# A change to a kernel

A Trainium2 kernel in raw Bass. Each change is traced through the code before it is run; then its result is given, and at the end why.

## The inputs

From the reference program:

~~~python
D_MODEL = 1024
BATCH = 1
SEQ = 256
DEPTH = 1
PLE_DIM = 256
HEAD_DIM = 64
D_MIX = D_MODEL
SB_HEADS = D_MIX // 2 // HEAD_DIM
RET_HEADS = D_MIX // 2 // HEAD_DIM
SB_WIDTH = SB_HEADS * HEAD_DIM
RET_WIDTH = RET_HEADS * HEAD_DIM
D_IN = 3 * SB_WIDTH + 4 * RET_WIDTH
Q_BLOCK = 128
RET_CHUNK = 128
ROPE_BASE = 10000.0
N_EXPERTS = 32
TOP_K = 4
D_EXPERT = D_MODEL
SWIGLU_LIMIT = 7.0
SWIGLU_ALPHA = 1.702
MOE_BLOCK = 128
EPS = 1e-6
GRID_W = 64
N_Q_HEADS = 8
N_KV_HEADS = 2
Q_PER_KV = N_Q_HEADS // N_KV_HEADS
ATTN_WIDTH = N_Q_HEADS * HEAD_DIM
KV_WIDTH = N_KV_HEADS * HEAD_DIM
ROPE_THETA = 10000.0
AXIAL_DIM = HEAD_DIM // 2
SSD_D_INNER = D_MODEL
SSD_HEADDIM = 64
SSD_HEADS = SSD_D_INNER // SSD_HEADDIM
SSD_GROUPS = 2
SSD_HEADS_PER_GROUP = SSD_HEADS // SSD_GROUPS
SSD_STATE = 128
CONV_K = 5
CHUNK = 128
CONV_CH = SSD_D_INNER + 2 * SSD_GROUPS * SSD_STATE
N_BRANCH = 2
D_FF = ((8 * D_MODEL // 3 + 255) // 256) * 256
D_IN_PROJ = sum(IN_SPLITS)
def setup_inputs(seed=0):
    out = dict(first_inputs(seed))
    for name, value in second_inputs(seed + 1).items():
        if name != "x":
            out[name + "_2"] = value
    return out
def setup_inputs(seed=0):
    import zlib
    import numpy as np
    out = dict(_drawn_inputs(seed))
    spreads = {}
    factors = {'sb_q_gain': 2.984,
     'b_up_gate': 4.549,
     'b_down': 5.169,
     'g_ple_norm': 8.0,
     'q_norm_2': 8.0,
     'k_norm_2': 8.0,
     'conv_b_2': 2.752}
    for name, (base, spread) in spreads.items():
        noise = np.random.default_rng([zlib.crc32(name.encode()), seed]).standard_normal(out[name].shape)
        drawn = base * np.exp(spread * noise) if base else spread * noise
        out[name] = __import__('jax').numpy.asarray(drawn.astype(out[name].dtype))
    for name, factor in factors.items():
        out[name] = (out[name] * factor).astype(out[name].dtype)
    return out
~~~

## The kernel

This version passes the check below. Parts that the changes do not touch are left out, as marked.

~~~python
from contextlib import ExitStack
import numpy as np
import concourse.bass as bass
from concourse import mybir
F32 = mybir.dt.float32
F32R = mybir.dt.float32r
I32 = mybir.dt.int32
U32 = mybir.dt.uint32
ALU = mybir.AluOpType
ACT = mybir.ActivationFunctionType
AX = mybir.AxisListType
P = 128
T = 256
NTB = T // P
D = 1024
KC = D // P
HD = 64
NH = 8
NSEG = 7
SEG_ORDER = (3, 4, 0, 1, 2, 5, 6)
E = 32
TOPK = 4
CAP = 64
PASSES = T // CAP
GROUP = 4
# ... lines 26 to 30 left out
SLOT = 2048
RING = 12
RAW = 8
BUF = 4
EXPERT_SLOT = (4, 6, 0, 2, 8, 10)
UPS = 4
PER_EXPERT = 6
# ... lines 38 to 40 left out
SSDH = 16
C_ID = 0
C_EPS = P
# ... lines 44 to 46 left out
C_NEG = C_EARLY + 5 * P
C_DM = C_NEG + P
# ... lines 49 to 54 left out
V_MIX, V_FFN, V_PLE, V_SSD, V_N1, V_N2 = (i * KC for i in range(6))
# ... lines 56 to 73 stand in the diff
PI2_C = float(2 * np.pi - PI2_A - np.float64(np.float32(2 * np.pi - PI2_A)))
# ... lines 75 to 89 left out
        at = C_DM + h * 2 * P
# ... lines 91 to 96 left out
    half = HD // 2
# ... lines 98 to 108 left out
def build_program(nc, a, out):
    w_in, w_out, w_up, w_down_e = a["w_in"][0], a["w_out"][0], a["w_up_gate"][0], a["w_down"][0]
    w_in2 = a["w_in_2"][0]
    pieces, number = [], {}
    def piece(name, src, chunks, width):
        number[name] = len(pieces)
# ... lines 115 to 120 left out
        for half in range(2):
            piece(("in", g, half), w_in[half * 512:(half + 1) * 512, g * 512:(g + 1) * 512], 4, 512)
    for half in range(2):
# ... lines 124 to 126 left out
    before_experts = len(pieces)
# ... lines 128 to 130 left out
    column_groups("ple_gate", a["w_ple_gate"][0], 0, 2)
# ... lines 132 to 150 left out
    keys = sorted(number, key=number.get)
    def raw_slot(key):
        n = number[key]
        return n % RAW if n < late else (n - late + FIRST_LATE) % RAW
    def landed_by(key):
        s = raw_slot(key)
        before = sum(1 for k in keys if raw_slot(k) == s and number[k] <= number[key])
# ... lines 158 to 160 left out
    with ExitStack() as ctx:
        def sb(name, cols, dt=F32, parts=P):
            return ctx.enter_context(nc.sbuf_tensor(name, [parts, cols], dt))
        sems = {}
        def sem(name):
# ... lines 166 to 172 stand in the diff
                 "ov_onehot ov_gathered ov_x ov_glu ov_sig ov_h ov_hT_ps ov_hT ov_y pass_end "
                 "x2 pT_ps pT ple_gate x3 dtT dt_ps dt_abs dt_sp a_exp adt cum_ps cum_done kv_sb q_sb conv silu_c "
# ... lines 175 to 182 left out
        bc = sb("bc", NBC)
        arena = sb("arena", 22 * 1024)
        vecT = sb("vecT", NVEC)
        stat = sb("stat", 128)
# ... lines 187 to 190 left out
        PS = ctx.enter_context(nc.psum_tensor("PS", [P, 8, 512], F32))
# ... lines 192 to 195 left out
        def cc(at, n=P, parts=P):
            return cst[0:parts, at:at + n]
        pos_i = nc.alloc_sbuf_tensor_at("pos_i", [P, T], I32, offset=arena_byte + 4 * 13312)
        flag_i = nc.alloc_sbuf_tensor_at("flag_i", [1, 100], I32, offset=arena_byte + 4 * 13184)
        ident = cc(C_ID)
        def area(at, n, parts=P):
            return arena[0:parts, at:at + n]
        def t3(ap, b):
            return ap.rearrange("p (b n) -> p b n", b=b)
        def banks(b, n):
            return PS[:, b:b + n, :].rearrange("p b n -> p (b n)")
# ... lines 207 to 210 left out
        X = area(0, 2048)
        XN = area(2048, 2048)
        XNT = pair("XNT", 4096, 6144, 2048)
        PR = [area(8192 + 1024 * g, 1024) for g in range(NSEG)]
        QKT = [area(15360, 1024), area(16384, 1024), PR[3], PR[4]]
        YT = pair("YT", 17408, 8192, 2048)
        SBT = [area(19456 + 768 * j, 768) for j in range(4)]
# ... lines 218 to 221 left out
        TMP = area(2048, 1024)
# ... lines 223 to 225 left out
        XNH, XNL = pair("XNS", 8192, 10240, 2048)
# ... lines 227 to 232 stand in the diff
        SPT = area(18432, 256)
        OH4 = parts_at("OH4", arena_byte + 4 * 18688, 2 * GROUP * CAP)
        OH = area(12288, 256)
        OHG = area(19712, 256)
        SEL = parts_at("SEL", arena_byte + 4 * 19968, P)
# ... lines 238 to 243 left out
        PIN = area(20992, 512)
        PT = pair("PT", 21504, 22016, 512)
        SG = area(8192, 2048)
# ... lines 247 to 278 left out
        HIGH = [parts_at(f"w_high{i}", ring_byte + 4 * SLOT * (RAW + i), SLOT) for i in range(BUF)]
        LOW = [parts_at(f"w_low{i}", ring_byte + 4 * SLOT * i, SLOT) for i in range(RAW)]
        def slot(s):
            return ring[:, s * SLOT:(s + 1) * SLOT]
# ... lines 283 to 292 left out
            def link(ins):
                n[0] += 1
                ins.then_inc(sem(name), 1)
                eng.wait_ge(sem(name), n[0])
# ... lines 297 to 309 left out
        FILL = (0, 1, 2, 3)
# ... lines 311 to 322 stand in the diff
            def load(key):
                n = number[key]
                if n >= RAW:
                    sp.wait_ge(sem("w_used"), place[keys[n - RAW]] + 1)
                fetch(key)
            def fetch(key):
                src, chunks, width = pieces[number[key]]
                s = raw_slot(key)
                sp.dma_start(slot(s)[:, 0:chunks * width].rearrange("p (k n) -> p k n", k=chunks), src).then_inc(landed[s], 16)
            for tb in range(NTB):
                sp.dma_start(X[:, tb * D:(tb + 1) * D], a["x"][0, tb * P:(tb + 1) * P, :]).then_inc(sem(("x_in0", "x_in1")[tb]), 16)
# ... lines 334 to 350 stand in the diff
                if j < UPS:
                    src = w_up[e, j * 256:(j + 1) * 256, :].rearrange("(p k) n -> p (k n)", p=P)
                else:
                    src = w_down_e[e, (j - UPS) * 512:(j - UPS + 1) * 512, :].rearrange("(p k) n -> p (k n)", p=P)
                sp.dma_start(slots2(EXPERT_SLOT[j]), src).then_inc(landed[EXPERT_SLOT[j]], 16)
            def expert_loads(e, turn):
                for j in range(PER_EXPERT):
                    sp.wait_ge(sem("w_used"), turn * PER_EXPERT + (before_experts - PER_EXPERT + j + 1))
# ... lines 359 to 361 left out
                    sp.wait_ge(sem("w_used"), max(n for n in range(late) if n % RAW in (s, s + 1)) + 1)
                else:
                    sp.wait_ge(sem("w_used"), before_experts)
# ... lines 365 to 367 left out
            sp.wait_ge(sem("flags"), 1)
            any_more = sp.value_load(flag_i[0:1, 96:97])
# ... lines 370 to 375 left out
                            sp.wait_ge(sem("w_used"), (p * E + e) * PER_EXPERT + (before_experts + PER_EXPERT * (E + 1)))
                            sp.sem_inc(sem("pass_end"), 1)
                        with sp.Else():
                            sp.wait_ge(sem("w_used"), (p * E + e) * PER_EXPERT + (before_experts + PER_EXPERT * E))
# ... lines 380 to 384 left out
                    sp.wait_ge(sem("w_used"), before_experts + PER_EXPERT * (ROUNDS - 1) + j // 2 + 1)
# ... lines 386 to 388 left out
                    sp.wait_ge(sem("w_used"), before_experts + PER_EXPERT * (E - 1) + j + 1)
# ... lines 390 to 396 left out
            for tb in range(NTB):
                sp.wait_ge(sem("done"), tb + 1)
                sp.dma_start(out[0, tb * P:(tb + 1) * P, :], X[:, tb * D:(tb + 1) * D]).then_inc(sem("out_stored"), 16)
            sp.wait_ge(sem("out_stored"), 2 * 16)
        @block.tensor
# ... lines 402 to 407 stand in the diff
                return nc.tensor.matmul(out, lhs[1], rhs[0], start=False, stop=stop)
            def transposes(src, bank, sem_name, ready, base):
                for tb in range(NTB):
                    pe.wait_ge(sem(ready), base + tb + 1)
                    for c in range(KC):
                        ins = nc.tensor.transpose(PS[:, bank + c // 2, (c % 2) * 256 + tb * P:(c % 2) * 256 + (tb + 1) * P],
                                                  t3(src, 2)[:, tb, c * P:(c + 1) * P], ident)
                        if tb == 1 and c % 2:
                            ins.then_inc(sem(sem_name), 1)
            def half_transposes(src, bank, sem_name):
                for c in range(4):
                    for tb in range(NTB):
                        ins = nc.tensor.transpose(PS[:, bank + c // 2, (c % 2) * 256 + tb * P:(c % 2) * 256 + (tb + 1) * P],
                                                  t3(src, 2)[:, tb, c * P:(c + 1) * P], ident)
                ins.then_inc(sem(sem_name), 1)
# ... lines 423 to 428 stand in the diff
            def takes(name, base):
# ... lines 430 to 451 left out
                ins.then_inc(sem("w_used"), 1)
# ... lines 453 to 461 left out
                ins.then_inc(sem("w_used"), 1)
# ... lines 463 to 469 left out
                ins.then_inc(sem("w_used"), 1)
# ... lines 471 to 482 left out
                ins.then_inc(sem("w_used"), 1)
            pe.wait_ge(sem("consts"), 16)
            pe.wait_ge(sem("xn"), 1)
# ... lines 486 to 500 left out
            def sb_z(b):
                if b == 0:
                    pe.wait_ge(sem("qkT"), 4)
# ... lines 504 to 512 left out
                ins.then_inc(sem("sb_z"), 1)
            def sb_tail(b):
                pe.wait_ge(sem("sb_m"), b + 1)
                if b:
                    pe.wait_ge(sem("yt"), b)
# ... lines 518 to 522 left out
                ins.then_inc(sem("sb_tail"), 1)
            def sb_pv(b):
                pe.wait_ge(sem("sb_e"), b + 1)
# ... lines 526 to 530 left out
                ins.then_inc(sem("sb_pv"), 1)
            seg(3, 0)
# ... lines 533 to 541 stand in the diff
            half_transposes(PR[3], 4, "qkT_ps")
            half_transposes(SWP, 6, "qkT_ps")
            seg(0, 0), seg(0, 1)
            pe.wait_ge(sem("qk_scaled"), 2)
            pe.wait_ge(sem("qkT"), 1)
# ... lines 547 to 550 left out
            pe.wait_ge(sem("qkT"), 2)
            half_transposes(PR[0], 4, "qkT_ps")
            seg(2, 0)
# ... lines 554 to 560 stand in the diff
            for b, (g, half) in enumerate(((5, 1), (6, 0), (6, 1))):
                sb_tail(b)
# ... lines 563 to 585 left out
                    pe.wait_ge(sem("yt"), 4)
# ... lines 587 to 591 left out
            ins.then_inc(sem("ret_y"), 1)
# ... lines 593 to 608 left out
            narrow_rows("router", 3)
# ... lines 610 to 625 stand in the diff
                    ins = nc.tensor.matmul(PS[64 * half:64 * half + E, 7, tb * P:(tb + 1) * P], t3(gate_of[:, :], 2)[:, tb, 0:E], ident,
                                           start=True, stop=True)
            ins.then_inc(sem("gT_ps"), 1)
# ... lines 629 to 647 left out
            def up_bias():
                for k in range(2):
                    nc.tensor.matmul(PS[:, 4 + k, :], SEL, BUP[:, k * 512:(k + 1) * 512], start=True, stop=False,
                                     skip_group_check=True)
# ... lines 652 to 661 left out
                    ins.then_inc(sem("w_used"), 1)
# ... lines 663 to 676 left out
                    ins.then_inc(sem("w_used"), 1)
            def scatter(sig):
                for tb in range(NTB):
                    for n in range(2):
                        ins = nc.tensor.matmul(PS[:, 2 * tb + n, :], SPT[64 * n:64 * n + 64, tb * P:(tb + 1) * P],
                                               YS[64 * n:64 * n + 64, :], start=False, stop=False, skip_group_check=True)
                ins.then_inc(sem(sig), 1)
# ... lines 684 to 689 left out
            pe.wait_ge(sem("late_in"), LATE_IN)
            pe.wait_ge(sem("bias_low"), 2)
            with pe.Fori(0, NGROUP // 2) as i:
                for u in range(2 * GROUP):
# ... lines 694 to 703 left out
                    pe.wait_ge(sem("y_slots"), e + 1)
# ... lines 705 to 710 stand in the diff
                    pe.wait_ge(sem("sT_slots"), e + 1)
                    pe.wait_ge(sem("hT"), e + 1)
                    down(e)
# ... lines 714 to 724 stand in the diff
                        with pe.If(more > 0):
# ... lines 726 to 736 left out
# ... lines 737 to 743 stand in the diff
                            pe.sem_inc(sem("ov_gathered"), 2)
                            pe.sem_inc(sem("ov_hT_ps"), 1)
                            pe.sem_inc(sem("scattered"), 1)
# ... lines 747 to 755 stand in the diff
# ... lines 756 to 774 left out
            ins.then_inc(sem("w_used"), 1)
# ... lines 776 to 942 left out
                ins.then_inc(sem("w_used"), 1)
        @block.scalar
        def _(act):
            link, _n = chain(act, "act_step")
            eps = cc(C_EPS, 1)
            act.dma_start(cst[:, 0:C_EARLY], a["consts"][:, 0:C_EARLY]).then_inc(sem("consts"), 16)
            vec_rows = [(V_MIX, KC, a["g_mix_norm"][0].rearrange("(r n) -> r n", n=P)),
# ... lines 950 to 955 left out
# ... lines 956 to 961 stand in the diff
                    m = done_splits[0]
                    if m >= BUF:
                        act.wait_ge(sem("w_used"), place[keys[m - BUF]] + 1)
                    split(m)
                    done_splits[0] += 1
            def split(m):
                key = keys[m]
                act.wait_ge(landed[raw_slot(key)], landed_by(key))
# ... lines 970 to 988 stand in the diff
                                                   ACT.Copy, scale=vecT[:, gain + c:gain + c + 1])
                    ins.then_inc(sem("xnT_high"), 1)
            def head_sd(i, n):
                act.wait_ge(sem("head_sq"), i)
                nc.scalar.activation(stat[:, 32:32 + n], stat[:, 8:8 + n], ACT.Sqrt, scale=1.0 / HD, bias=eps).then_inc(sem("head_sd"), 1)
            def group_out(at):
                g = SEG_ORDER[at]
                split_to(2 * at + (4 if at < 5 else 3))
                act.wait_ge(sem("w_used"), place[("in", g, 1)] + 1)
                dst, func = (TMP, ACT.Square) if at < 4 else (PR[g], ACT.Silu if g == NSEG - 1 else ACT.Copy)
# ... lines 999 to 1007 stand in the diff
            nc.scalar.activation(COS, ANG, ACT.Sin, scale=0.5).then_inc(sem("trig"), 1)
# ... lines 1009 to 1012 left out
# ... lines 1013 to 1020 stand in the diff
            sb_softplus(0)
            for b in range(4):
                if b < 3:
                    split_to(11 + b)
                act.wait_ge(sem("sb_t"), b + 1)
                nc.scalar.activation(SBT[2 + b % 2], SBT[2 + b % 2], ACT.Exp).then_inc(sem("sb_e"), 1)
# ... lines 1027 to 1029 left out
                    group_out(5)
# ... lines 1031 to 1079 stand in the diff
                        more = act.value_load(flag_i[0:1, bass.ds(p * E + e, 1)])
# ... lines 1081 to 1096 left out
                act.wait_ge(sem("w_used"), before_experts + PER_EXPERT * ROUNDS)
                for m in range(late, late + BUF):
                    split(m)
            with act.Else():
                for m in range(late, late + BUF):
                    act.wait_ge(sem("w_used"), before_experts + PER_EXPERT * (E - 1) + EXPERT_SLOT.index((RAW + m % BUF) // 2 * 2) + 1)
# ... lines 1103 to 1116 stand in the diff
            act.dma_start(ROTT, a["consts"][:, C_ROT:C_ROT + 2 * T]).then_inc(sem("late_in"), 16)
# ... lines 1118 to 1124 left out
            act.wait_ge(sem("w_used"), place["dt"] + 1)
# ... lines 1126 to 1138 left out
            act.wait_ge(sem("w_used"), place[("q", 0, 1)] + 1)
            nc.scalar.activation(t3(SQ2[:, 0:1024], 2), PS[:, 0:2, :], ACT.Square).then_inc(sem("q_sb"), 1)
            split_to(number["kv"] + 3)
            act.wait_ge(sem("w_used"), place["kv"] + 1)
# ... lines 1143 to 1149 left out
                act.wait_ge(sem("w_used"), place[("gates", u, 1)] + 1)
# ... lines 1151 to 1180 left out
                    act.wait_ge(sem("w_used"), place[("z", g, 1)] + 1)
# ... lines 1182 to 1194 left out
            def post_norm(key, first_rows):
                split_to(number[key] + 2)
                load_table(ACT.Sqrt)
                for tb in range(NTB):
# ... lines 1199 to 1201 left out
                        act.wait_ge(sem("w_used"), place[key] + 1)
                    link(nc.scalar.activation(XN[:, tb * D:(tb + 1) * D], banks(4 + 2 * tb, 2), ACT.Square,
                                              accum_out=stat[:, tb:tb + 1]))
                    nc.scalar.activation(stat[:, 2 + tb:3 + tb], stat[:, tb:tb + 1], ACT.Sqrt, scale=1.0 / D,
                                         bias=eps).then_inc(sem("post_sd"), 1)
# ... lines 1207 to 1212 left out
                act.wait_ge(sem("w_used"), place[("gate", j)] + 1)
# ... lines 1214 to 1219 left out
        def _(dve):
# ... lines 1221 to 1223 left out
            def norm(i, src=X, dst=XN):
                for tb in range(NTB):
                    dve.wait_ge(sem("rms"), 2 * i + tb + 1)
                    link(V.reciprocal(stat[:, 6 + tb:7 + tb], stat[:, 2 + tb:3 + tb]))
# ... lines 1228 to 1235 stand in the diff
                        ins = stt(XNT[1][:, cols], PS[:, NORM_BANK[i] + b, (c % 2) * 256:(c % 2) * 256 + 256],
                                  vecT[:, gain + c:gain + c + 1], XNT[0][:, cols].bitcast(F32), ALU.mult, ALU.subtract)
                    ins.then_inc(sem("xnT"), 1)
# ... lines 1239 to 1260 left out
            norm(0)
            dve.wait_ge(sem("vecT_ps"), 1)
# ... lines 1263 to 1269 stand in the diff
            link(ts(TURN, ANG, TWO_PI_INV, ROUND, ALU.mult, ALU.add))
# ... lines 1271 to 1273 left out
            ts(ANG, ANG, PI_IN, -PI_IN, ALU.min, ALU.max).then_inc(sem("trig_r"), 1)
            dve.wait_ge(sem("trig"), 2)
# ... lines 1276 to 1296 left out
                dve.wait_ge(sem("qkT_ps"), 2 * n + 2)
# ... lines 1298 to 1300 left out
                tt(out, out, ROT, ALU.add).then_inc(sem("qkT"), 1)
# ... lines 1302 to 1312 left out
            dve.wait_ge(sem("qkT_ps"), 5)
            ts(QKT[0], banks(4, 2), gains1[:, 4:5], None, ALU.mult).then_inc(sem("qkT"), 1)
            dve.wait_ge(sem("qkT_ps"), 6)
            ts(QKT[1], banks(6, 2), gains1[:, 5:6], None, ALU.mult).then_inc(sem("qkT"), 1)
            z, tail = PS[:, 4:6, 0:384], PS[:, 6:8, 0:384]
            t0, t1 = (t3(x, 2) for x in SBT[:2])
# ... lines 1319 to 1321 left out
                low(YT[1][:, cols], PS[:, 6, 0:256], YT[0][:, cols]).then_inc(sem("yt"), 1)
            for b in range(4):
                t3_ = t3(SBT[2 + b % 2], 2)
                dve.wait_ge(sem("sb_l"), b + 1)
                stt(t1, z, 0.0, t0, ALU.max, ALU.add).then_inc(sem("sb_m"), 1)
                stt(t3_, z, 0.0, t0, ALU.min, ALU.subtract).then_inc(sem("sb_z_read"), 1)
                if b:
                    yt_low(b - 1)
# ... lines 1330 to 1335 stand in the diff
                dve.wait_ge(sem("ret_s"), h + 1)
                dm = cc(C_DM + h * 256, 256)
# ... lines 1338 to 1343 left out
            dve.wait_ge(sem("ret_y"), 1)
# ... lines 1345 to 1357 left out
            for b in range(2):
# ... lines 1359 to 1364 stand in the diff
                tt(x, x, banks(2 * tb, 2), ALU.add).then_inc(sem("x1"), 1)
# ... lines 1366 to 1372 stand in the diff
                V.reciprocal(stat[:, 6 + tb:7 + tb], stat[:, 2 + tb:3 + tb]).then_inc(sem("xn"), 1)
# ... lines 1374 to 1381 left out
            dve.wait_ge(sem("xn"), 4)
# ... lines 1383 to 1434 left out
            def gathered_out(sig):
                tt(XG[0][:, 0:512].rearrange("p (c s) -> p c s", c=KC), PS[:, 6, :].rearrange("p (c s) -> p c s", c=KC),
# ... lines 1437 to 1450 stand in the diff
            V.tensor_copy(flag_i[0:1, 0:97], flag_f[0:1, 0:97]).then_inc(sem("flags"), 1)
            dve.wait_ge(sem("flags"), 1)
# ... lines 1453 to 1458 stand in the diff
                    q, e = u % GROUP, i * (2 * GROUP) + u
# ... lines 1460 to 1463 left out
                    dve.wait_ge(sem("w_used"), e * PER_EXPERT + (before_experts + UPS))
# ... lines 1465 to 1472 left out
                    dve.wait_ge(sem("w_used"), e * PER_EXPERT + (before_experts + PER_EXPERT))
                    V.tensor_copy(YS, PS[:, 7, :]).then_inc(sem("y_slots"), 1)
# ... lines 1475 to 1481 stand in the diff
                    with dve.Fori(0, E) as e:
# ... lines 1483 to 1489 stand in the diff
                            one_hot_weighted(e, 0, slots)
# ... lines 1491 to 1494 left out
                            dve.wait_ge(sem("w_used"), t * PER_EXPERT + (before_experts + UPS + PER_EXPERT * E))
# ... lines 1496 to 1502 left out
                            dve.wait_ge(sem("w_used"), t * PER_EXPERT + (before_experts + PER_EXPERT * (E + 1)))
                            V.tensor_copy(YS, PS[:, 7, :]).then_inc(sem("ov_y"), 1)
                            dve.wait_ge(sem("ov_y"), t + 1)
                            dve.sem_inc(sem("pass_end"), 1)
                        with dve.Else():
                            for s in ("ov_onehot", "ov_x", "ov_glu", "ov_h", "ov_y"):
                                dve.sem_inc(sem(s), 1)
# ... lines 1510 to 1529 stand in the diff
                tt(x, x, sg, ALU.add).then_inc(sem("x3"), 1)
# ... lines 1531 to 1534 left out
                dve.wait_ge(sem("w_used"), place[("xbc", pair)] + 1)
# ... lines 1536 to 1590 left out
            dve.wait_ge(sem("late_in"), LATE_IN + 16)
# ... lines 1592 to 1684 left out
            for g in range(2):
                dve.wait_ge(sem("w_used"), place[("attn_proj", g)] + 1)
                part = g4[:, :, g * 512:(g + 1) * 512]
# ... lines 1688 to 1713 left out
                dve.wait_ge(sem("w_used"), place[("up", j)] + 1)
# ... lines 1715 to 1722 left out
        def _(pool):
# ... lines 1724 to 1730 stand in the diff
                ins.then_inc(sem("w_low"), 1)
_INS = ["x", "p", "positions", "g_mix_norm", "w_in", "sb_q_gain", "sb_k_gain", "ret_q_gain", "ret_k_gain",
# ... lines 1733 to 1752 left out
~~~

## The check

Each version is built for the chip and then run in the instruction-level simulator with its race detector on. The run must end, and the outputs must be finite and agree with the reference within bounds. A version can fail by a data race, a semaphore race, a deadlock, NaN or inf, wrong values, a read of memory that it has not written, or a refusal by the build. The simulator fills memory that was never written with NaN and refuses most reads of bytes that still belong to an earlier tile. The race detector takes semaphore waits and drains, with what follows from them, as order. Queue order serves between TensorE's matmuls and transposes, except in the row-tile case below; on another engine it does not order a compute instruction's write after an earlier compute instruction's read, whatever the distance. It also counts as data races, when nothing orders them, two engines on one PSUM bank and 32-partition quadrant, reads included; two matmuls from different row tiles of one tiling mode into one bank and quadrant; and two Pool instructions in which different Q7 cores both read or both write the same 16 partitions, the cores being counted from each operand's start partition. A wait on an engine's compute instruction covers its earlier compute instructions. Most reads of SBUF or PSUM bytes last written under another tensor's name are refused, padding included.

## Change 1, to the kernel above

~~~diff
--- before.py
+++ after.py
@@ -56,18 +56,14 @@
 V_CW = 6 * KC
 V_CB = V_CW + CONVK * CC
 NVEC = V_CB + CC
-B_SBQ, B_SBK, B_RQ, B_RK, B_Q2, B_K2 = (i * HD for i in range(6))
-B_GG = 6 * HD
+B_SBQ, B_SBK, B_RQ, B_RK, B_Q2, B_K2 = 0, HD, 2 * HD, 4 * HD, 6 * HD, 8 * HD
+B_GG = 10 * HD
 B_GB = B_GG + 512
 B_RT = B_GB + 512
 B_DTB = B_RT + E
 B_ALOG = B_DTB + 2 * SSDH
 B_DSK = B_ALOG + 2 * SSDH
-B_Q2S = B_DSK + SSDH
-B_K2S = B_Q2S + HD
-B_RQS = B_K2S + HD
-B_RKS = B_RQS + HD
-NBC = B_RKS + HD
+NBC = B_DSK + SSDH
 TWO_PI_INV = float(1.0 / (2 * np.pi))
 PI2_A = 6.28125
 PI2_B = float(np.float32(2 * np.pi - PI2_A))
@@ -166,7 +162,7 @@
             return sems[name]
         names = ("consts consts_late vecs gains x_in0 x_in1 late_in post2_in w_used dve_step act_step vecT_ps vecT "
                  "rms xn xnT_ps xnT_high xnT w_high w_low yt_high ybT_high pT_high attT_high attn_out first_rows sb_z_read proj_sb head_sq head_sd "
-                 "qkT_ps qkT sb_z sb_a sb_l sb_m sb_tail sb_t sb_e sb_pv yt trig_r trig "
+                 "qkT_ps qkT sb_z first_low sb_l sb_m sb_tail sb_t sb_e sb_pv yt trig_r trig "
                  "qk_scaled ret_s ret_w ret_y yb ybT_ps ybT x1 "
                  "logitT logit_ps neg_max ex mask pos_ps flags gates gT_ps gT "
                  "xn_high xn_low bias_high bias_low onehot weighted sel gathered spread x_slots glu sig h_done hT_ps hT sT_slots y_slots scattered "
@@ -227,6 +223,7 @@
         XG = [area(4096 + 2048 * j, 2048) for j in range(2)]
         BUR = area(12288, 1024)
         BUP = parts_at("BUP", arena_byte + 4 * 13312, 1024)
+        BDS = area(15360, 512)
         GLU, SIG, LIN, HH = (area(15360 + 512 * j, 512) for j in range(4))
         HTS = area(17408, 512)
         YS = area(17920, 512)
@@ -311,12 +308,14 @@
         NORM_BANK = (4, 4, 4, 4, 0, 0)
         FIRST_ROUNDS = (6, 4, 5, 7)
         LATE_IN = 7 * 16
-        GAINS = [(B_SBQ, "sb_q_gain"), (B_SBK, "sb_k_gain"), (B_RQ, "ret_q_gain"), (B_RK, "ret_k_gain"),
-                 (B_Q2, "q_norm_2"), (B_K2, "k_norm_2"), (B_GG, "ret_gn_gain"), (B_GB, "ret_gn_bias"),
-                 (B_RT, "b_router"), (B_DTB, "dt_bias_f_2"), (B_DTB + SSDH, "dt_bias_b_2"),
+        FIRST_LOW = 2
+        GAINS = [(B_GG, "ret_gn_gain"), (B_GB, "ret_gn_bias"), (B_RT, "b_router"), (B_DTB, "dt_bias_f_2"), (B_DTB + SSDH, "dt_bias_b_2"),
                  (B_ALOG, "a_log_f_2"), (B_ALOG + SSDH, "a_log_b_2"), (B_DSK, "d_skip_2")]
-        SWAPPED = [(B_Q2S, "q_norm_2", 2), (B_K2S, "k_norm_2", 2), (B_RQS, "ret_q_gain", 1), (B_RKS, "ret_k_gain", 1)]
-        GAINS_IN = (1 + len(GAINS) + 2 * len(SWAPPED)) * 16
+        HEAD_ROWS = [(B_RQ, "ret_q_gain"), (B_RQ + HD, "ret_q_gain"), (B_RK, "ret_k_gain"), (B_RK + HD, "ret_k_gain"),
+                     (B_SBQ, "sb_q_gain"), (B_SBK, "sb_k_gain"), (B_Q2, "q_norm_2"), (B_K2, "k_norm_2")]
+        SWAPPED = [(B_Q2 + HD, "q_norm_2"), (B_K2 + HD, "k_norm_2")]
+        GAINS_IN = (1 + len(HEAD_ROWS) + 2 * len(SWAPPED)) * 16
+        LATE_CONSTS = (1 + len(GAINS)) * 16
         block = ctx.enter_context(nc.Block())
         @block.sync
         def _(sp):
@@ -334,17 +333,12 @@
             for key in keys[:3]:
                 load(key)
             sp.dma_start(pos_i[:, :], a["positions"].to_broadcast([P, T])).then_inc(sem("gains"), 16)
-            for at, name in GAINS:
-                n = a[name].shape[1]
-                sp.dma_start(bc[:, at:at + n], a[name].to_broadcast([P, n])).then_inc(sem("gains"), 16)
-            for at, name, parts in SWAPPED:
-                dst = bc[:, at:at + HD].rearrange("p (i b j) -> p i b j", i=parts, b=2)
-                src = a[name].to_broadcast([P, HD]).rearrange("p (i b j) -> p i b j", i=parts, b=2)
-                for b in range(2):
-                    sp.dma_start(dst[:, :, b, :], src[:, :, 1 - b, :]).then_inc(sem("gains"), 16)
             for key in keys[3:RAW]:
                 load(key)
             sp.dma_start(cst[:, C_EARLY:], a["consts"][:, C_EARLY:NCST]).then_inc(sem("consts_late"), 16)
+            for at, name in GAINS:
+                n = a[name].shape[1]
+                sp.dma_start(bc[:, at:at + n], a[name].to_broadcast([P, n])).then_inc(sem("consts_late"), 16)
             for key in keys[RAW:late]:
                 load(key)
             def expert_load(e, j):
@@ -402,6 +396,8 @@
         def _(pe):
             def arrived(key):
                 pe.wait_ge(sem("w_low"), number[key] + 1)
+                if number[key] < FIRST_LOW:
+                    pe.wait_ge(sem("first_low"), number[key] + 1)
             def product(out, lhs, rhs, start, stop):
                 nc.tensor.matmul(out, lhs[0], rhs[0], start=start, stop=False)
                 nc.tensor.matmul(out, lhs[0], rhs[1], start=False, stop=False)
@@ -423,6 +419,8 @@
             def norm_T(i):
                 if i == 1:
                     transposes(X, NORM_BANK[i], "xnT_ps", "x1", 0)
+                elif i == 2:
+                    transposes(X, NORM_BANK[i], "xnT_ps", "x2", 0)
                 else:
                     transposes(NY if i == 4 else XN, NORM_BANK[i], "xnT_ps", "xn", 2 * i)
             T_ready = [None, 0]
@@ -533,9 +531,9 @@
             seg(3, 1)
             seg(4, 0), seg(4, 1)
             pe.wait_ge(sem("gains"), GAINS_IN)
-            for j, at in enumerate((B_RQ, B_RQS, B_RK, B_RKS, B_SBQ, B_SBK, B_Q2, B_Q2S, B_K2, B_K2S)):
+            for j, at in enumerate((B_RQ, B_RQ + HD // 2, B_RK, B_RK + HD // 2, B_SBQ, B_SBK, B_Q2, B_Q2 + HD, B_K2, B_K2 + HD)):
                 for odd in range(2):
-                    ins = nc.tensor.matmul(PS[64 * odd:64 * odd + 64, 4, j:j + 1], bc[:, at:at + HD], cc(C_ID, 1), start=True, stop=True)
+                    ins = nc.tensor.matmul(PS[64 * odd:64 * odd + 64, 4, j:j + 1], bc[0:1, at:at + HD], cc(C_ID, 1, 1), start=True, stop=True)
             ins.then_inc(sem("vecT_ps"), 1)
             pe.wait_ge(sem("qk_scaled"), 1)
             pe.wait_ge(sem("vecT"), 2)
@@ -554,7 +552,7 @@
             pe.wait_ge(sem("qk_scaled"), 4)
             half_transposes(PR[1], 6, "qkT_ps")
             seg(2, 1)
-            pe.wait_ge(sem("consts_late"), 16)
+            pe.wait_ge(sem("consts_late"), LATE_CONSTS)
             sb_z(0)
             seg(5, 0)
             pe.wait_ge(sem("proj_sb"), 5)
@@ -610,16 +608,17 @@
             pe.wait_ge(sem("logitT"), 1)
             narrow_transposes(LGT, 3, "logit_ps")
             pe.wait_ge(sem("y_slots"), 1)
+            pe.wait_ge(sem("bias_low"), 2)
             for b in range(3):
-                nc.tensor.matmul(PS[:, b, :], SEL.bitcast(F32), cc(C_DM, 512), start=True, stop=False, skip_group_check=True)
+                nc.tensor.matmul(PS[:, b, :], SEL, BUP[:, 0:512], start=True, stop=False, skip_group_check=True)
             pe.wait_ge(sem("mask"), 1)
-            nc.tensor.matmul(PS[:, 3, :], SEL.bitcast(F32), cc(C_DM, 512), start=True, stop=False, skip_group_check=True)
             m = t3(MASK, 2)
             nc.tensor.matmul(PS[:, 5, 0:E], cc(C_LT), m[:, 0, :], start=True, stop=True)
             nc.tensor.matmul(PS[:, 5, E:2 * E], cc(C_ONE), m[:, 0, :], start=True, stop=False)
             nc.tensor.matmul(PS[:, 5, E:2 * E], cc(C_LT), m[:, 1, :], start=False, stop=True)
             nc.tensor.matmul(PS[:, 5, 2 * E:3 * E], cc(C_ONE), m[:, 0, :], start=True, stop=False)
             nc.tensor.matmul(PS[:, 5, 2 * E:3 * E], cc(C_ONE), m[:, 1, :], start=False, stop=True).then_inc(sem("pos_ps"), 1)
+            nc.tensor.matmul(PS[:, 3, :], SEL, BUP[:, 0:512], start=True, stop=False, skip_group_check=True)
             pe.wait_ge(sem("gates"), 1)
             for half in range(2):
                 for tb in range(NTB):
@@ -705,6 +704,9 @@
                     scatter("scattered")
                     pe.wait_ge(sem("weighted"), e + 1)
                     spread("spread")
+                    if u == GROUP:
+                        pe.wait_ge(sem("flags"), 1)
+                        any_more = pe.value_load(flag_i[0:1, 96:97])
                     pe.wait_ge(sem("h_done"), e + 1)
                     pe.wait_ge(sem("x_slots"), e + 4)
                     h_transposes("hT_ps")
@@ -714,11 +716,15 @@
                     if q == 0:
                         pe.wait_ge(sem("onehot"), i * 2 + (u // GROUP + 2))
                     gather_round(q)
-            pe.wait_ge(sem("y_slots"), E + 1)
-            scatter("scattered")
-            pe.wait_ge(sem("flags"), 1)
-            any_more = pe.value_load(flag_i[0:1, 96:97])
+            def last_scatter():
+                pe.wait_ge(sem("y_slots"), E + 1)
+                for tb in range(NTB):
+                    for n in range(2):
+                        ins = nc.tensor.matmul(PS[:, 2 * tb + n, :], SPT[64 * n:64 * n + 64, tb * P:(tb + 1) * P],
+                                               YS[64 * n:64 * n + 64, :], start=False, stop=False, skip_group_check=True)
+                    ins.then_inc(sem("scattered"), 1)
             with pe.If(any_more > 0):
+                last_scatter()
                 with pe.Fori(0, PASSES - 1) as p:
                     with pe.Fori(0, E) as e:
                         more = pe.value_load(flag_i[0:1, bass.ds(p * E + e, 1)])
@@ -737,7 +743,7 @@
                             down(t + E)
                             pe.wait_ge(sem("ov_y"), t + 1)
                             scatter("scattered")
-                            pe.wait_ge(sem("scattered"), t + (E + 2))
+                            pe.wait_ge(sem("scattered"), t + (E + 3))
                             pe.sem_inc(sem("pass_end"), 1)
                         with pe.Else():
                             pe.sem_inc(sem("w_used"), PER_EXPERT)
@@ -747,9 +753,9 @@
                         pe.nop()
                 pe.nop()
             with pe.Else():
-                pe.wait_ge(sem("scattered"), E + 1)
+                last_scatter()
+                pe.wait_ge(sem("w_used"), before_experts + PER_EXPERT * E)
                 pe.sem_inc(sem("w_used"), PER_EXPERT * (PASSES - 1) * E)
-                pe.sem_inc(sem("scattered"), (PASSES - 1) * E)
             pe.nop()
             norm_T(2)
             takes("xnT", 8)
@@ -956,6 +962,12 @@
                         (V_CB, CC, a["conv_b_2"][0].rearrange("(r n) -> r n", n=P))]
             for at, rows, src in vec_rows:
                 act.dma_start(VECS[at:at + rows, :], src).then_inc(sem("vecs"), 16)
+            for at, name in HEAD_ROWS:
+                act.dma_start(bc[0:1, at:at + HD], a[name]).then_inc(sem("gains"), 16)
+            for at, name in SWAPPED:
+                dst, src = (x.rearrange("o (i b j) -> o i b j", i=2, b=2) for x in (bc[0:1, at:at + HD], a[name]))
+                for b in range(2):
+                    act.dma_start(dst[:, :, b, :], src[:, :, 1 - b, :]).then_inc(sem("gains"), 16)
             done_splits = [0]
             def split_to(n):
                 while done_splits[0] <= min(n, len(keys) - 1):
@@ -970,19 +982,21 @@
                 nc.scalar.activation(HIGH[m % BUF][:, 0:size(key)], slot(raw_slot(key))[:, 0:size(key)], ACT.Copy).then_inc(sem("w_high"), 1)
             def load_table(func):
                 link(nc.scalar.activation(stat[:, 122:123], eps, func))
+            def square(tb, ready, src=X, scratch=XN):
+                if ready:
+                    act.wait_ge(sem(ready), tb + 1)
+                else:
+                    act.wait_ge(sem(("x_in0", "x_in1")[tb]), 16)
+                link(nc.scalar.activation(scratch[:, tb * D:(tb + 1) * D], src[:, tb * D:(tb + 1) * D], ACT.Square,
+                                          accum_out=stat[:, tb:tb + 1]))
+                nc.scalar.activation(stat[:, 2 + tb:3 + tb], stat[:, tb:tb + 1], ACT.Sqrt, scale=1.0 / D,
+                                     bias=eps).then_inc(sem("rms"), 1)
             def norm(i, ready, src=X, scratch=XN):
                 load_table(ACT.Sqrt)
                 for tb in range(NTB):
-                    if ready:
-                        act.wait_ge(sem(ready), tb + 1)
-                    else:
-                        act.wait_ge(sem(("x_in0", "x_in1")[tb]), 16)
-                    link(nc.scalar.activation(scratch[:, tb * D:(tb + 1) * D], src[:, tb * D:(tb + 1) * D], ACT.Square,
-                                              accum_out=stat[:, tb:tb + 1]))
-                    nc.scalar.activation(stat[:, 2 + tb:3 + tb], stat[:, tb:tb + 1], ACT.Sqrt, scale=1.0 / D,
-                                         bias=eps).then_inc(sem("rms"), 1)
-            def norm_evac(i, gain):
-                for b in range(4):
+                    square(tb, ready, src, scratch)
+            def norm_evac(i, gain, banks_of=range(4)):
+                for b in banks_of:
                     act.wait_ge(sem("xnT_ps"), 4 * i + b + 1)
                     for c in (2 * b, 2 * b + 1):
                         ins = nc.scalar.activation(XNT[0][:, c * 256:(c + 1) * 256], PS[:, NORM_BANK[i] + b, (c % 2) * 256:(c % 2) * 256 + 256],
@@ -999,9 +1013,11 @@
                 nc.scalar.activation(dst, banks(2 * (at % 2), 2), func).then_inc(sem("proj_sb"), 1)
             act.wait_ge(sem("consts"), 16)
             norm(0, None)
-            split_to(2)
+            split_to(0)
             act.wait_ge(sem("vecT"), 1)
-            norm_evac(0, V_MIX)
+            norm_evac(0, V_MIX, (0, 1))
+            split_to(1)
+            norm_evac(0, V_MIX, (2, 3))
             split_to(3)
             act.wait_ge(sem("trig_r"), 1)
             nc.scalar.activation(SIN, ANG, ACT.Sin).then_inc(sem("trig"), 1)
@@ -1013,8 +1029,7 @@
             t0 = t3(SBT[0], 2)
             def sb_softplus(b):
                 act.wait_ge(sem("sb_z"), b + 1)
-                nc.scalar.activation(t0, z, ACT.Abs).then_inc(sem("sb_a"), 1)
-                act.wait_ge(sem("sb_a"), b + 1)
+                link(nc.scalar.activation(t0, z, ACT.Abs))
                 link(nc.scalar.activation(t0, t0, ACT.Exp, scale=-1.0))
                 nc.scalar.activation(t0, t0, ACT.Ln, bias=1.0).then_inc(sem("sb_l"), 1)
             group_out(4)
@@ -1031,49 +1046,51 @@
                 act.wait_ge(sem("sb_pv"), b + 1)
                 nc.scalar.activation(YT[0][:, b * 256:(b + 1) * 256], PS[:, 6, 0:256], ACT.Copy).then_inc(sem("yt_high"), 1)
             group_out(6)
+            act.wait_ge(sem("ret_y"), 1)
+            up_rows = a["b_up_gate"][0].rearrange("e (k h n) -> h e k n", k=2, h=2)
+            for h in range(2):
+                for part in range(2):
+                    at = 64 * h + 32 * part
+                    act.dma_start(BUR[at:at + E, :].rearrange("e (k n) -> e k n", k=2), up_rows[h]).then_inc(sem("late_in"), 16)
+            for half in range(2):
+                act.dma_start(BDS[64 * half:64 * half + E, :], a["b_down"][0][:, half * 512:(half + 1) * 512]).then_inc(sem("late_in"), 16)
+            act.dma_start(t3(PIN, 2), a["p"][0][0].rearrange("(b p) d -> p b d", p=P)).then_inc(sem("late_in"), 16)
             head_sd(5, 16)
             split_to(before_experts - 1)
             for b in range(2):
                 act.wait_ge(sem("ybT_ps"), b + 1)
                 nc.scalar.activation(YT[0][:, 1024 + b * 512:1536 + b * 512], PS[:, 6 + b, :], ACT.Copy).then_inc(sem("ybT_high"), 1)
-            norm(1, "x1")
+            act.wait_ge(sem("late_in"), LATE_IN)
+            nc.scalar.activation(BUP, BUR, ACT.Copy).then_inc(sem("bias_high"), 1)
+            load_table(ACT.Sqrt)
+            square(0, "x1")
             norm_evac(1, V_FFN)
-            up_rows = a["b_up_gate"][0].rearrange("e (k h n) -> h e k n", k=2, h=2)
-            for h in range(2):
-                for part in range(2):
-                    at = 64 * h + 32 * part
-                    act.dma_start(BUR[at:at + E, :].rearrange("e (k n) -> e k n", k=2), up_rows[h]).then_inc(sem("late_in"), 16)
+            square(1, "x1")
             for tb in range(NTB):
                 act.wait_ge(sem("xn"), 2 + tb + 1)
                 nc.scalar.activation(feature_pairs(XNH, tb), pairs_of(X, tb), ACT.Copy, scale=stat[:, 6 + tb:7 + tb]).then_inc(sem("xn_high"), 1)
                 if tb == 0:
                     act.wait_ge(sem("w_used"), place["router"] + 1)
                     nc.scalar.activation(LGT, PS[0:E, 3, 0:256], ACT.Copy).then_inc(sem("logitT"), 1)
-            act.wait_ge(sem("y_slots"), 1)
-            for half in range(2):
-                act.dma_start(YS[64 * half:64 * half + E, :], a["b_down"][0][:, half * 512:(half + 1) * 512]).then_inc(sem("late_in"), 16)
-            act.dma_start(t3(PIN, 2), a["p"][0][0].rearrange("(b p) d -> p b d", p=P)).then_inc(sem("late_in"), 16)
             load_table(ACT.Exp)
             act.wait_ge(sem("neg_max"), 1)
             for tb in range(NTB):
                 nc.scalar.activation(EXM[:, tb * E:(tb + 1) * E], logit[:, tb * E:(tb + 1) * E], ACT.Exp,
                                      bias=stat[:, 4 + tb:5 + tb]).then_inc(sem("ex"), 1)
-            act.wait_ge(sem("late_in"), LATE_IN)
-            nc.scalar.activation(BUP, BUR, ACT.Copy).then_inc(sem("bias_high"), 1)
             act.wait_ge(sem("gT_ps"), 1)
             link(nc.scalar.activation(SPT[0:E, :], PS[0:E, 7, 0:256], ACT.Copy))
             nc.scalar.activation(SPT[64:64 + E, :], PS[64:64 + E, 7, 0:256], ACT.Copy).then_inc(sem("gT"), 1)
             def sigmoid(sig_in, sig_out, value):
                 act.wait_ge(sem(sig_in), value)
                 nc.scalar.activation(SIG, GLU, ACT.Sigmoid, scale=1.702).then_inc(sem(sig_out), 1)
+            act.wait_ge(sem("flags"), 1)
+            any_more = act.value_load(flag_i[0:1, 96:97])
             with act.Fori(0, E) as e:
                 sigmoid("glu", "sig", e + 1)
                 act.wait_ge(sem("spread"), e + 1)
                 nc.scalar.activation(SPT, PS[:, 7, 0:256], ACT.Copy).then_inc(sem("sT_slots"), 1)
                 act.wait_ge(sem("hT_ps"), e + 1)
                 nc.scalar.activation(HTS, PS[:, 6, :], ACT.Copy).then_inc(sem("hT"), 1)
-            act.wait_ge(sem("flags"), 1)
-            any_more = act.value_load(flag_i[0:1, 96:97])
             with act.If(any_more > 0):
                 with act.Fori(0, PASSES - 1) as p:
                     with act.Fori(0, E) as e:
@@ -1103,14 +1120,18 @@
                     split(m)
             done_splits[0] = late + BUF
             act.nop()
+            load_table(ACT.Sqrt)
+            norm_evac(2, V_PLE)
             norm(2, "x2")
-            norm_evac(2, V_PLE)
             split_to(number[("ple_proj")])
             act.wait_ge(sem("pT_ps"), 1)
             nc.scalar.activation(PT[0], PS[:, 6, :], ACT.Copy).then_inc(sem("pT_high"), 1)
             split_to(number[("ple_gate", 1, 1)] + 3)
             act.wait_ge(sem("w_used"), place[("ple_gate", 1, 1)] + 1)
-            nc.scalar.activation(SG, banks(0, 4), ACT.Sigmoid).then_inc(sem("ple_gate"), 1)
+            for tb in range(NTB):
+                act.wait_ge(sem("xn"), 2 * 2 + tb + 1)
+                nc.scalar.activation(SG[:, tb * D:(tb + 1) * D], banks(2 * tb, 2), ACT.Sigmoid,
+                                     scale=stat[:, 6 + tb:7 + tb]).then_inc(sem("ple_gate"), 1)
             split_to(number["ple_proj"] + 3)
             norm(3, "x3")
             norm_evac(3, V_N1)
@@ -1228,8 +1249,8 @@
                     ts(dst[:, tb * D:(tb + 1) * D], src[:, tb * D:(tb + 1) * D], stat[:, 6 + tb:7 + tb], None, ALU.mult).then_inc(sem("xn"), 1)
             def low(out, value, high):
                 return tt(out, value, high.bitcast(F32), ALU.subtract)
-            def norm_evac(i, gain):
-                for b in range(4):
+            def norm_evac(i, gain, banks_of=range(4)):
+                for b in banks_of:
                     dve.wait_ge(sem("xnT_high"), 4 * i + b + 1)
                     for c in (2 * b, 2 * b + 1):
                         cols = slice(c * 256, (c + 1) * 256)
@@ -1263,7 +1284,14 @@
             link(V.tensor_copy(gain_pairs, PS[:, 0, NVEC:NVEC + KC]))
             V.tensor_copy(vecT[:, :], PS[:, 0, 0:NVEC]).then_inc(sem("vecT"), 1)
             dve.wait_ge(sem("vecT"), 1)
-            norm_evac(0, V_MIX)
+            def first_low(m):
+                dve.wait_ge(sem("w_high"), m + 1)
+                at = slice(SLOT // 2, SLOT)
+                low(LOW[raw_slot(keys[m])][:, at], slot(raw_slot(keys[m]))[:, at], HIGH[m % BUF][:, at]).then_inc(sem("first_low"), 1)
+            first_low(0)
+            norm_evac(0, V_MIX, (0, 1))
+            first_low(1)
+            norm_evac(0, V_MIX, (2, 3))
             dve.wait_ge(sem("gains"), GAINS_IN)
             link(V.tensor_copy(ANG, pos_i[:, :]))
             link(ts(ANG, ANG, cc(C_FRQ, 1), None, ALU.mult))
@@ -1330,6 +1358,7 @@
                 dve.wait_ge(sem("sb_z_read"), b + 1)
                 dve.wait_ge(sem("sb_tail"), b + 1)
                 tt(t3_, t3_, tail, ALU.subtract).then_inc(sem("sb_t"), 1)
+            link(V.memset(BDS, 0.0))
             for h in range(NH):
                 if h == 2:
                     yt_low(3)
@@ -1359,6 +1388,9 @@
                 dve.wait_ge(sem("ybT_high"), b + 1)
                 cols = slice(1024 + b * 512, 1536 + b * 512)
                 low(YT[1][:, cols], PS[:, 6 + b, :], YT[0][:, cols]).then_inc(sem("ybT"), 1)
+            dve.wait_ge(sem("bias_high"), 1)
+            for at in (32, 96):
+                low(BUP[at:at + E, :], BUR[at:at + E, :], BUP[at:at + E, :]).then_inc(sem("bias_low"), 1)
             for tb, (name, n) in enumerate((("first_rows", 1), ("w_used", place[("out", 1, 1)] + 1))):
                 dve.wait_ge(sem(name), n)
                 x = X[:, tb * D:(tb + 1) * D]
@@ -1366,7 +1398,7 @@
             dve.wait_ge(sem("x1"), 2)
             link(V.memset(SPT, 0.0))
             link(V.memset(SEL.bitcast(F32), 0.0))
-            V.memset(YS, 0.0).then_inc(sem("y_slots"), 1)
+            V.tensor_copy(YS, BDS).then_inc(sem("y_slots"), 1)
             norm_evac(1, V_FFN)
             for tb in range(NTB):
                 dve.wait_ge(sem("rms"), 2 + tb + 1)
@@ -1437,14 +1469,11 @@
                    spread_last(gain_pairs, CAP), ALU.mult).then_inc(sem(sig), 1)
             slots0 = cc(C_SLOT)
             group_one_hots(0)
+            dve.wait_ge(sem("gT_ps"), 1)
             select(0).then_inc(sem("sel"), 1)
             for q in range(4):
                 dve.wait_ge(sem("gathered"), q + 1)
                 group_round_out(XG[0], q, FIRST_ROUNDS[q])
-                if q == 0:
-                    dve.wait_ge(sem("bias_high"), 1)
-                    for at in (32, 96):
-                        low(BUP[at:at + E, :], BUR[at:at + E, :], BUP[at:at + E, :]).then_inc(sem("bias_low"), 1)
             for p in range(PASSES - 1):
                 link(ts(flag_f[0:1, p * E:(p + 1) * E], counts, float(CAP * (p + 1)), None, ALU.is_gt))
             link(V.reduce_max(flag_f[0:1, 96:97], flag_f[0:1, 0:E], AX.X))
@@ -1453,6 +1482,8 @@
             dve.wait_ge(sem("gates"), 1)
             for tb in range(NTB):
                 link(ts(XN[:, tb * D:(tb + 1) * D], X[:, tb * D:(tb + 1) * D], stat[:, 6 + tb:7 + tb], None, ALU.mult))
+            dve.wait_ge(sem("flags"), 1)
+            any_more = dve.value_load(flag_i[0:1, 96:97])
             start = count[0]
             with dve.Fori(0, NGROUP // 2) as i:
                 for u in range(2 * GROUP):
@@ -1475,7 +1506,6 @@
                     dve.wait_ge(sem("gathered"), e + (GROUP + 1))
                     group_round_out(XG[(u // GROUP + 1) % 2], q)
             count[0] = start + 2 * E
-            any_more = dve.value_load(flag_i[0:1, 96:97])
             start = count[0]
             with dve.If(any_more > 0):
                 with dve.Fori(0, PASSES - 1) as p:
@@ -1483,7 +1513,7 @@
                         more = dve.value_load(flag_i[0:1, bass.ds(p * E + e, 1)])
                         with dve.If(more > 0):
                             t = p * E + e
-                            dve.wait_ge(sem("scattered"), t + (E + 1))
+                            dve.wait_ge(sem("scattered"), t + (E + 2))
                             slots = cst[:, bass.ds(p * P + (C_SLOT + P), P)]
                             one_hot(e, 0, slots)
                             one_hot(e, 1, slots)
@@ -1510,20 +1540,23 @@
                             dve.sem_inc(sem("dve_step"), 2)
                         dve.nop()
                 dve.nop()
+                dve.wait_ge(sem("scattered"), E + 2 + (PASSES - 1) * E)
             with dve.Else():
                 dve.sem_inc(sem("dve_step"), 2 * (PASSES - 1) * E)
             count[0] = start + 2 * (PASSES - 1) * E
-            dve.wait_ge(sem("scattered"), E + 1 + (PASSES - 1) * E)
             for tb in range(NTB):
+                dve.wait_ge(sem("scattered"), E + tb + 1)
                 x = X[:, tb * D:(tb + 1) * D]
                 tt(x, x, banks(2 * tb, 2), ALU.add).then_inc(sem("x2"), 1)
             dve.wait_ge(sem("x2"), 2)
-            norm(2)
             norm_evac(2, V_PLE)
+            for tb in range(NTB):
+                dve.wait_ge(sem("rms"), 2 * 2 + tb + 1)
+                V.reciprocal(stat[:, 6 + tb:7 + tb], stat[:, 2 + tb:3 + tb]).then_inc(sem("xn"), 1)
             dve.wait_ge(sem("pT_high"), 1)
             low(PT[1], PS[:, 6, :], PT[0]).then_inc(sem("pT"), 1)
-            dve.wait_ge(sem("ple_gate"), 1)
             for tb, (name, n) in enumerate((("first_rows", 2), ("w_used", place["ple_proj"] + 1))):
+                dve.wait_ge(sem("ple_gate"), tb + 1)
                 dve.wait_ge(sem(name), n)
                 x, sg = X[:, tb * D:(tb + 1) * D], SG[:, tb * D:(tb + 1) * D]
                 link(tt(sg, sg, banks(4 + 2 * tb, 2), ALU.mult))
@@ -1724,7 +1757,7 @@
             for m, key in enumerate(keys):
                 pool.wait_ge(sem("w_high"), m + 1)
                 quarter = size(key) // 4
-                for part in range(4):
+                for part in range(2 if m < FIRST_LOW else 4):
                     at = slice(part * quarter, (part + 1) * quarter)
                     ins = nc.gpsimd.tensor_tensor(LOW[raw_slot(key)][:, at], slot(raw_slot(key))[:, at], HIGH[m % BUF][:, at].bitcast(F32),
                                                   ALU.subtract)
~~~

### Trace

1. The hunks in order.
 - The `bc` offsets become SBQ 0, SBK 64, RQ 128, RK 256, Q2 384, K2 512, GG 640. The swapped names go.
 - Semaphore `sb_a` becomes `first_low`. `BDS` is added at arena 15360..15872.
 - SP moves the wide gain loads to `consts_late`.
 - PE gains a `first_low` wait, x2-fed transposes, K=1 gain matmuls, changed zero matmuls of banks 0-3 (only bank 3's is moved), an early flag load, and a last scatter with two increments.
 - ACT issues the head-row loads, moves the bias loads after `ret_y`, splits norm 1, and scales the PLE sigmoid per block.
 - DVE makes half of two low parts, clears and copies `BDS`, and waits per block.
 - Pool does two quarters of pieces 0 and 1.

2. Gain counts. `gains` takes pos_i 1, HEAD_ROWS 8 and 2 SWAPPED x 2 = 4, so 13 x 16, which equals `(1 + 8 + 4) * 16`. `consts_late` takes 1 + 8 = 9 x 16 = `LATE_CONSTS`. Both are waited for in full at the printed waits.

3. Do the new columns hold the old values? RQ is written twice, at 128 and 192. The read at `B_RQ + HD // 2` = 160..223 gives elements 32..63 then 0..31, the old parts=1 swap. Q2+64 = 448 is filled with i=2, b=2, j=16, the old parts=2 swap. The matmul has K=1: `bc[0:1, ...]` times `cc(C_ID, 1, 1)`, which is 1.0. Only partition 0 is read and only it is written. All twenty matmuls use row tile 0, so no second row tile meets bank 4.

4. Who orders the late gains for DVE? PE waits `LATE_CONSTS` before `sb_z(0)`, and DVE's loop waits `sb_l`, set by ACT after `sb_z`. B_GG and everything later in `bc` is read after that in the printed order. Reads in left-out lines cannot be checked.

5. The first two low parts. LOW[s] and slot(s) are the same bytes. Pool writes columns 0..1023 and DVE 1024..2047, both under the w_low name, and size is 4*512 = 2048. PE waits `w_low` and `first_low` at number+1. Reuse of the raw slot and of HIGH goes through `w_used`, which PE raises after those waits. That holds if seg calls `arrived`, whose call is left out.

6. Can the start deadlock? ACT: norm, split 0 (w_high 1), vecT, evacuations 1 and 2, split 1 (w_high 2), evacuations 3 and 4. DVE: vecT, w_high 1, xnT_high 1 and 2, w_high 2, xnT_high 3 and 4. The orders match. `split_to(0)` performs exactly one split.

7. `BDS` shares QKT[0]. Is the memset ahead of PE's last read? At b=3 DVE waited `sb_l` 4, hence `sb_z` 4, which follows PE's reads. The memset is linked. ACT's DMAs follow `ret_y`, raised by PE after it consumed DVE's later `ret_w`, so the write order holds. Rows 32..63 and 96..127 keep zeros. `V.tensor_copy(YS, BDS)` follows DVE's `bias_high` wait, which follows ACT's wait for LATE_IN = 7*16 (4 BUR, 2 BDS, 1 PIN). YS is written after both x1 increments, with the YT reads done by then.

8. The earlier loads land on BUR 12288..13311 (PR[4]), PIN 20992..21503 (SBT[2]) and, through ACT, BUP 13312..14335 (PR[5]). PE's reads of these precede `ret_y`. The gate PR[6] at 14336 is untouched. Could the group-norm scratch of lines 1345-1357 lie here? Those lines and some areas are left out, so that stays open. flag_i at 13184 is written after DVE's `bias_low` reads and later waits.

9. The zero matmuls: `SEL` was memset before y_slots 1, and BUP is complete at bias_low 2, so the products are 0 times finite. Bank 3 is now cleared after pos_ps, later than before, so the logits' readers are further behind. Could `select(0)` overwrite SEL while PE still reads it? DVE now waits `gT_ps`, whose matmul follows the bank 3 one, and matmuls complete in order, as the Trainium skill's tensor engine page states. PE's gT needs `gates` from DVE; this closes if `gates` is raised before that point, in left-out code, as the computation order suggests.

10. Norm 1. ACT: square(0), four evacuations waiting xnT_ps 5..8, square(1). PE's transposes need only x1 1 and 2, which DVE raises with no rms wait. rms reaches 4 before DVE's waits 3 and 4 need it. No cycle.

11. Scatter counts. The loop adds E = 32, and last_scatter makes 33 and then 34. DVE reads banks 0-1 at 33 while PE writes banks 2-3: different banks. In the overflow, t=0: DVE waits 34, PE's scatter makes 35 = t+E+3. At t=95 the total is 130, DVE's `E + 2 + 96`. In PE's Else the wait for w_used at before_experts + 192 precedes its sequencer increment, so no engine increment is outstanding there.

12. The early flag loads: DVE raises `flags` after gathers 1..4, before its loop. PE reads at u=4 and keeps the register past the loop. ACT's load needs only earlier work, since gT is already behind it. Each of the four trips reloads the same value, and the load dominates the exit.

13. norm_T(2) now waits x2 1, then 2. Are banks 4-7 free? x2 comes after DVE's last gather evacuation, and ACT's hT and sT_slots reads were waited for by PE. DVE's tb=1 addition reads banks 2-3 and X block 1 while PE transposes X block 0 into banks 4-7. They are disjoint.

14. Does postponing the norm keep the values? The gate product is linear in X rows, tokens lie on partitions, and `scale=stat[:, 6 + tb:7 + tb]` applies the same reciprocal. The column gain stays in XNT. rms gives 5 and 6, and xn reaches 5 and 6 as ACT waits. ple_gate reaches 1 and 2, matching DVE's `tb + 1`. The base 6 for norm 3 is kept. ACT writes the XN scratch only after x2, hence after PE's gathers.

15. `sb_a` gives way to `link`, which still waits for Abs before Exp. No printed user remains.

16. No printed fault is found. The riskiest access is the early DMA into `BDS`, PIN and BUR over retention memory, closed by ACT's `ret_y` wait as far as the printed lines reach. What remains is the left-out scratch placement. The forecast is a pass.

Verdict before the run: it passes the check (chance of passing: 77 in 100).

### Result

The version passed the check. It also gave the right result on a Trainium2 chip.

## Why change 1 passed

A near version failed with a data race:

~~~text
RaceCondition: Single-core race (core 0)
WRITE(SEL_59) without proper synchronization with prior op READ(SEL_59) which is PE instruction #692, but this WRITE is only synchronized with PE instructions through #691.
Prior Instruction I-1247 :  PE Matmult out=[dt.float32@PS_set+1536:[[4096, 128], [1, 512]]] in=[dt.float32r@BUP_57_set:[[1024, 128], [1, 512]], dt.float32r@SEL_59_set:[[128, 128], [1, 128]]] start_tensor_calc=True stop_tensor_calc=False tile_size=(128, 128) tile_position=(0, 0) 
Current Instruction I-6095 : DVE TensorCopy out=[dt.float32r@SEL_59_set:[[128, 64], [1, 64]]] in=[dt.float32@cst_set+3492:[[3526, 64], [0, 64]]] 
~~~

From that version to this one:

~~~diff
--- before.py
+++ after.py
@@ -1470,4 +1470,5 @@
             slots0 = cc(C_SLOT)
             group_one_hots(0)
+            dve.wait_ge(sem("gT_ps"), 1)
             select(0).then_inc(sem("sel"), 1)
             for q in range(4):
~~~

The place that could most easily break is the reuse of `SEL`. The zeroing matmul of `PS[:, 3, :]` reads `SEL`. The change moves it from before the position matmuls to after the one that raises `pos_ps`, so an order obtained through `pos_ps` no longer covers that read. DVE's `select(0)` then writes `SEL`.

This version adds `dve.wait_ge(sem("gT_ps"), 1)` just before `select(0)`. PE raises `gT_ps` on the last gate matmul, which is issued after the bank 3 matmul. The tensor engine page says that matmuls complete in program order, and the check states that a wait on an engine's compute instruction covers its earlier compute instructions.

The near version lacks only that line. Its message names the pair: PE #692 reads `SEL_59` and writes `PS_set+1536`, which is 3 * 512, bank 3. The DVE TensorCopy that writes `SEL_59` is ordered only through #691, likely the `pos_ps` matmul.

In the kernel before the change, the bank 3 matmul stood ahead of the `pos_ps` increment, so the old order covered it. The deciding rule is that a write to an operand needs an order after its last read on another engine; it comes from the check and the message.

The trace in hindsight. The forecast was right. Step 9 decided it: it asked whether `select(0)` could overwrite `SEL` during the moved matmul and closed it with `gT_ps`. Recounted, 13 and 9 DMA groups, `scattered` 33, 34 and 130, and `LATE_IN` 7 hold. Step 16 named the `BDS`, PIN and BUR DMAs as riskiest, but the near version broke at `SEL`. Steps 4, 5, 7, 8 and 9 rest partly on left-out lines: the `bc` readers, `seg`'s call of `arrived`, the `ret_w` wait, the scratch areas, and where `gates` is raised. The pass settles that these cause no detected race or deadlock in the simulated run.

To carry over. When a matmul is moved past the instruction whose semaphore released its operand's buffer, check that the next writer of that buffer on another engine is ordered after the matmul's new place, for instance by a wait for an increment on that matmul or on a later compute instruction of its engine.
